# A change to a kernel

A Trainium2 kernel in raw Bass. Each change is traced through the code before it is run; then its result is given, and at the end why.

## The inputs

From the reference program:

~~~python
D_MODEL = 1024
BATCH = 1
SEQ = 256
DEPTH = 2
DEC_BATCH = 8
DEC_SEQ = 4
PAST_LEN = 2048
PAGE_SIZE = 128
N_A_LAYERS = DEPTH // 2
N_B_LAYERS = DEPTH - N_A_LAYERS
N_DENSE = (DEPTH + 1) // 2
N_MOE = DEPTH // 2
RW_HEAD_DIM = 64
RW_HEADS = D_MODEL // RW_HEAD_DIM
RW_LORA_DECAY = 64
RW_LORA_ICLR = 64
RW_LORA_GATE = 160
RW_GN_EPS = 64e-5
N_HEADS = 16
HEAD_DIM = D_MODEL // N_HEADS
N_KV_HEADS = 4
HEADS_PER_KV = N_HEADS // N_KV_HEADS
N_BRANCH = 3
CMP_BLOCK = 32
CMP_STRIDE = 16
CMP_RATIO = CMP_BLOCK // CMP_STRIDE
CMP_HIDDEN = HEAD_DIM
SLC_BLOCK = 64
SLC_TOP = 16
WINDOW = 512
SLC_QBLOCK = 64
WIN_QBLOCK = 128
ATTN_SCALE = HEAD_DIM ** -0.5
D_FF = 2816
N_EXPERTS = 8
TOP_K = 2
MOE_BLOCK = 128
RMS_EPS = 1e-6
kernel_name = 'rwkv7_yoco_nsa_moe_decode_step'
~~~

The reference program's inputs, by name, type and shape:

~~~text
x_prompt: float32 [1, 256, 1024]
x_sample: float32 [8, 4, 1024]
cache_cmp_kv: float32 [160, 128, 2, 4, 64]
cache_slc_kv: float32 [160, 128, 2, 4, 64]
state_win_kv: float32 [8, 512, 2, 4, 64]
state_wkv: float32 [1, 8, 16, 64, 64]
state_shift: float32 [1, 8, 1024]
page_table: int32 [8, 16]
norm_g: float32 [2, 2, 1024]
rw_mix: float32 [1, 6, 1024]
rw_vec: float32 [1, 7, 1024]
rw_w_rkv: float32 [1, 3, 1024, 1024]
rw_w_o: float32 [1, 1024, 1024]
rw_decay_w1: float32 [1, 1024, 64]
rw_decay_w2: float32 [1, 64, 1024]
rw_iclr_w1: float32 [1, 1024, 64]
rw_iclr_w2: float32 [1, 64, 1024]
rw_gate_w1: float32 [1, 1024, 160]
rw_gate_w2: float32 [1, 160, 1024]
ffn_w_gate: float32 [1, 1024, 2816]
ffn_w_up: float32 [1, 1024, 2816]
ffn_w_down: float32 [1, 2816, 1024]
moe_router: float32 [1, 1024, 8]
moe_w_gate: float32 [1, 8, 1024, 2816]
moe_w_up: float32 [1, 8, 1024, 2816]
moe_w_down: float32 [1, 8, 2816, 1024]
kv_norm_g: float32 [1024]
w_kv: float32 [1024, 1536]
k_norm_g: float32 [3, 64]
cmp_pe: float32 [2, 32, 64]
cmp_w1: float32 [2, 32, 64, 64]
cmp_w2: float32 [2, 64, 64]
w_qg: float32 [1, 1024, 1072]
q_norm_g: float32 [1, 64]
w_o: float32 [1, 1024, 1024]
~~~

## The kernel

This version passes the check below. Parts that the changes do not touch are left out, as marked.

~~~python
import math
from contextlib import ExitStack
import concourse.bass as bass
from concourse import mybir
ALU = mybir.AluOpType
ACT = mybir.ActivationFunctionType
F32 = mybir.dt.float32
I32 = mybir.dt.int32
AX = mybir.AxisListType.X
P = 128
D = 1024
DC = D // P
NP = 256
NB, DS = 8, 4
NS = NB * DS
NT = NP + NS
HD = 64
NH = D // HD
CH = 64
F_FF = 2816
FC = F_FF // P
NE = 8
# ... lines 23 to 50 left out
    def sb(self, name, shape, dt=F32, side="left"):
        return self.ctx.enter_context(self.nc.sbuf_tensor(f"{self.name}.{name}", shape, dt, side=side))
    def bank(self, name, shape=(P, 512)):
# ... lines 54 to 60 left out
def stage_load(nc, G, io):
    with Scope(nc, "load") as s:
# ... lines 63 to 69 left out
        bank = [s.bank(f"b{i}") for i in range(6)]
        with nc.Block() as block:
# ... lines 72 to 79 left out
            def _(act):
                rows = lambda name: io[name].rearrange("a i (c p) -> (a i c) p", p=P)
                for out, src in ((va[0:48, :], rows("rw_mix")), (va[48:104, :], rows("rw_vec")),
# ... lines 83 to 85 left out
                    act.dma_start(out, src).then_inc(vec_in, 16)
# ... lines 87 to 106 left out
            def _(pe):
# ... lines 108 to 122 left out
                nc.tensor.transpose(bank[5][:, 256:260], vc[:, :], G.ident[0:4, 0:4]).then_inc(turned, 1)
# ... lines 124 to 133 left out
def stage_norm(nc, G, name, gamma, xn, ahead, work, bank, keep=None):
    with Scope(nc, name) as s:
        sq, std, rstd = xn, work[:, 0], work[:, 1] if keep is None else keep[:, :]
        squared, summed, rooted, inv = (s.sem(x) for x in ("squared", "summed", "rooted", "inverted"))
# ... lines 138 to 155 left out
        def _(dve):
            dve.wait_ge(rooted, 1)
            nc.vector.reciprocal(rstd, std).then_inc(inv, 1)
            dve.wait_ge(inv, 1)
# ... lines 160 to 162 left out
def stage_rwkv_in(nc, G, R, io, idle):
    with Scope(nc, "rin") as s:
# ... lines 165 to 174 left out
        bank = [s.bank(f"b{i}") for i in range(8)]
# ... lines 176 to 194 left out
        with nc.Block() as block:
            @block.gpsimd
            def _(pool):
# ... lines 198 to 218 left out
                spare = G.level[:, 6, :]
                for l in range(6):
                    c(nc.gpsimd.tensor_tensor(G.level[:, l, :], G.level[:, l + 1, :], G.level[:, l, :], ALU.subtract))
                for l in range(6):
                    c(nc.gpsimd.tensor_tensor(spare, G.level[:, l, :], G.mask4[:, 0, :], ALU.mult))
                    if l:
                        c(nc.gpsimd.tensor_tensor(spare, G.level[:, l, :], spare, ALU.subtract))
# ... lines 226 to 231 stand in the diff
                load_rkv(sp, 2)
                sp.wait_ge(evac, 2)
                sp.dma_start(io["shift_prompt"][0], shrows[0:1, :]).then_inc(shdma, 16)
# ... lines 235 to 259 left out
            def _(pe):
# ... lines 261 to 266 left out
                def first(n, name, lo, m):
# ... lines 268 to 335 left out
def stage_derive(nc, G, R, W):
    with Scope(nc, "der") as s:
# ... lines 338 to 343 left out
        bank = [s.bank(f"b{i}") for i in range(8)]
        dchain, kk_raw, sq_ready, rk_ready = s.sem("dve_step"), s.sem("kk_raw"), s.sem("sq_ready"), s.sem("rk_ready")
        sums, clamped, rooted, inv = s.sem("sums"), s.sem("clamped"), s.sem("rooted"), s.sem("inverted")
# ... lines 347 to 349 left out
        W.rows = rows
        NV = NP // CH
        with nc.Block() as block:
            @block.vector
            def _(dve):
# ... lines 355 to 380 left out
                nc.vector.reciprocal(hs[:, 1, :], hs[:, 0, :]).then_inc(inv, 1)
# ... lines 382 to 430 left out
            def _(pe):
# ... lines 432 to 441 left out
                pe.wait_ge(inv, 1)
# ... lines 443 to 471 left out
PER_LEVEL = 7
def side_uses():
    uses = {}
# ... lines 475 to 499 stand in the diff
def stage_wkv(nc, G, R, W, io, outer):
    W.y, W.ys = outer.sb("y", [P, 2, D]), outer.sb("y_sample", [P, DS, HD])
    with Scope(nc, "wkv") as s:
# ... lines 503 to 512 stand in the diff
        side_mm, side_free = s.sem("side_products"), [s.sem(f"side_free{i}") for i in range(2)]
        first, u_mm, um, t_mm, t_ev, tt_mm, tt_ev = (s.sem(n) for n in (
            "first_level", "u_products", "u_masked", "inv_products", "inv_copied", "inv_t_products", "inv_t_copied"))
# ... lines 516 to 521 stand in the diff
        def filled(eng, key):
            eng.wait_ge(side_mm, uses[key] + 1)
        def emptied(eng, key):
            eng.wait_ge(side_free[uses[key] % 2], uses[key] // 2 + 1)
        def reserve(pe, key):
            if uses[key] >= 2:
                pe.wait_ge(side_free[uses[key] % 2], uses[key] // 2)
        def free(ins, key):
            ins.then_inc(side_free[uses[key] % 2], 1)
# ... lines 531 to 543 stand in the diff
                    for i in range(4):
                        last = nc.tensor.transpose(side_of(key)[:, P * i:P * i + P], W.ar[:, 4 * (m % 2) + i, 0, tile(m // 2)],
                                                   G.ident[:, :])
                    last.then_inc(side_mm, 1)
# ... lines 548 to 570 stand in the diff
                    if l >= 2:
# ... lines 572 to 583 stand in the diff
                    reserve(pe, key)
                    pe.wait_ge(tt_ev, 10 * m + 8 + st + 1)
                    emptied(pe, ("z", m))
# ... lines 587 to 612 stand in the diff
                    reserve(pe, key)
                    for i in range(4):
                        col = slice(P * (4 * (m % 2) + i), P * (4 * (m % 2) + i) + P)
                        last = nc.tensor.matmul(side_of(key)[:, P * i:P * i + P], Gt[rows, i, 0].rearrange("t q f -> t (q f)"),
                                                W.bht[rows, m // 2, col], start=True, stop=True)
                    last.then_inc(side_mm, 1)
                def state_add(m, j):
# ... lines 620 to 626 left out
                    last.then_inc(side_mm, 1)
                def state_step(ch):
                    for q in range(2):
# ... lines 630 to 633 left out
                        for m in (2 * (ch // 2), 2 * (ch // 2) + 1):
                            emptied(pe, ("m1", m, ch % 2))
                            if ch == 1:
                                emptied(pe, ("m2", m, 0))
                        for c in range(DC):
                            last = nc.tensor.matmul(side_of(key)[f, HD * c:HD * c + HD], M1[f, ch % 2, c, :], state(ch)[f, c, :],
                                                    start=True, stop=True)
                        last.then_inc(side_mm, 1)
                def state_output(ch):
                    for q in range(2):
# ... lines 644 to 656 stand in the diff
                    first_inverse(0, st)
                for m in range(4):
                    for l in range(1, 6):
# ... lines 660 to 664 left out
                        if m and l == 2:
                            state_map(m - 1, 0)
                            state_map(m - 1, 1)
# ... lines 668 to 687 stand in the diff
                            state_output(1)
                    if m < 3:
                        first_inverse(m + 1, 0)
# ... lines 691 to 707 left out
                for c in range(DC):
                    last = nc.tensor.transpose(t_bank[c // 4][0:HD, P * (c % 4):P * (c % 4) + P], state(4)[:, c, :], G.ident[:, :])
                last.then_inc(st_mm, 1)
# ... lines 711 to 717 stand in the diff
                def sample(n):
                    pair, k, x = n // 18, n % 18 // 2, n % 2
                    t, vs = pair // 2, slice(SQ * (2 * (pair % 2) + x), SQ * (2 * (pair % 2) + x) + SQ)
                    S, o = Ss[:, vs, :], tmp[:, x]
# ... lines 722 to 739 left out
                        last = op(S, S, o, ALU.add)
                    elif k == 7:
                        last = op(o, S, over_k(0, t), ALU.mult)
# ... lines 743 to 767 stand in the diff
                            emptied(dve, ("m2", m, j))
                    if ch > 1:
                        dve.wait_ge(s_ready, ch - 1)
                    step(op(S1[:, :, :], state(ch), W.wc[:, :, ch].unsqueeze(2).to_broadcast([P, DC, HD]), ALU.mult))
                    step(op(S1[:, :, :], S1[:, :, :], M2[:, ch % 2], ALU.add))
                    for q in range(2):
                        key, f = ("s", ch, q), slice(HD * q, HD * q + HD)
# ... lines 775 to 780 left out
                def state_output(ch):
                    rows = slice(CH * (ch % 2), CH * (ch % 2) + CH)
                    for m in (2 * (ch // 2), 2 * (ch // 2) + 1):
                        emptied(dve, ("y2", m))
                    for q in range(2):
                        key = ("y", ch, q)
# ... lines 787 to 818 stand in the diff
                            state_output(1)
                for n in range(20 * PER_LEVEL, SAMPLE_OPS):
                    sample(n)
# ... lines 822 to 824 left out
                    state_output(ch)
            @block.scalar
            def _(act):
# ... lines 828 to 838 stand in the diff
                def abar_and_z(m):
                    by_head = lambda key: side_of(key)[:, :].rearrange("p (h f) -> p h f", f=HD)
                    copy_side(("abar", m), AZ[:, :, 0, :], by_head(("abar", m)))
                    copy_side(("z", m), AZ[:, :, 1, :], by_head(("z", m)))
# ... lines 843 to 851 left out
                def diagonal(key, dst, m, j):
                    filled(act, key)
                    for q in range(2):
                        f = slice(HD * q, HD * q + HD)
                        src = side_of(key)[f, :].rearrange("p (c q v) -> p c q v", c=4, q=2)[:, :, q, :]
# ... lines 857 to 887 left out
                for half in range(2):
                    nc.scalar.copy(so[:, 512 * half:512 * half + 512], t_bank[half][0:HD, :]).then_inc(st_ev, 1)
            @block.sync
            def _(sp):
                sp.dma_start(Ss[:, :, :], io["state_wkv"][0].rearrange("b h v k -> (b h) v k")).then_inc(st_in, 16)
# ... lines 893 to 900 left out
                sp.dma_start(io["wkv_sample"][0].rearrange("b h v k -> (b h) v k"), Ss[:, :, :]).then_inc(st_out, 16)
def stage_rwkv_out(nc, G, R, W, io):
    with Scope(nc, "rout") as s:
# ... lines 904 to 906 left out
        bank = [s.bank(f"b{i}") for i in range(8)]
        wo_in, dchain, centred, squared = s.sem("wo_in"), s.sem("dve_step"), s.sem("centred"), s.sem("squared")
        var, rooted, normed, spread = s.sem("var"), s.sem("rooted"), s.sem("normed"), s.sem("rows_in")
        turned, zr, mm, ev = s.sem("turned"), s.sem("z_ready"), s.sem("products"), s.sem("added")
        y3 = W.y[:, :, :].rearrange("p a (h d) -> p (a h) d", d=HD)
        n1 = 2 * NH
        with nc.Block() as block:
# ... lines 914 to 921 left out
            def _(dve):
# ... lines 923 to 936 left out
                for n in range(5):
                    dve.wait_ge(turned, n + 1)
                    for c in range(4 if n < 4 else DC):
                        cc, p = (4 * (n % 2) + c, n // 2) if n < 4 else (c, 2)
# ... lines 941 to 958 left out
            def _(pe):
                pe.wait_ge(normed, 1)
                for n in range(4):
                    for c in range(4):
                        cc = 4 * (n % 2) + c
# ... lines 964 to 983 left out
def stage_ffn(nc, G, io):
    with Scope(nc, "ffn") as s:
# ... lines 986 to 988 left out
        W = s.sb("w", [P, RING, 2 * DC * GW])
        WH, WL = (s.sb(n, [P, 2, 2 * DC * GW], F32R) for n in ("w_hi", "w_lo"))
        HH, HL = (s.sb(n, [P, FC, NT], F32R) for n in ("hidden_hi", "hidden_lo"))
        silu_b, H = s.sb("silu", [P, 2, NT]), s.sb("hidden", [P, 2, NT])
        bank = [s.bank(f"b{i}") for i in range(8)]
# ... lines 994 to 1018 left out
        with nc.Block() as block:
# ... lines 1020 to 1025 left out
            def _(pe):
                pe.wait_ge(xlo, 1)
                for f in range(FC):
# ... lines 1029 to 1033 left out
                    hi, lo = (t.rearrange("p (x k n) -> p x k n", x=2, k=DC) for t in (WH[:, n % 2], WL[:, n % 2]))
# ... lines 1035 to 1041 left out
                for j in range(ND):
                    n = NG + j
                    pe.wait_ge(ready, n + 1)
                    hi, lo = (t[:, 0:size(n)].rearrange("p (k n) -> p k n", n=D) for t in (WH[:, n % 2], WL[:, n % 2]))
# ... lines 1046 to 1109 left out
def stage_kv(nc, G, K, io):
    with Scope(nc, "kv") as s:
# ... lines 1112 to 1115 left out
        bank = [s.bank(f"b{i}") for i in range(8)]
        w_in = [s.sem(f"w_in{i}") for i in range(2)]
        mm, ev, sqr, ss, root, inv, spread, normed = (s.sem(n) for n in (
# ... lines 1119 to 1129 left out
        with nc.Block() as block:
# ... lines 1131 to 1162 left out
            def _(pe):
# ... lines 1164 to 1177 left out
                pe.wait_ge(inv, 1)
# ... lines 1179 to 1208 left out
            def _(dve):
# ... lines 1210 to 1217 left out
                nc.vector.tensor_tensor(K.idx[:, :], K.idx[:, :], part[:, :].to_broadcast([P, NB]), ALU.add).then_inc(idx_made, 1)
                dve.wait_ge(root, 1)
                nc.vector.reciprocal(hs[:, 1, :], hs[:, 0, :]).then_inc(inv, 1)
# ... lines 1221 to 1241 left out
def stage_compress(nc, G, K, io):
    PAIRS = SUB // 2
    with Scope(nc, "cmp") as s:
        second_rows = s.sb("rows", [P, RW])
        Z = [K.Z0, second_rows]
        XT = s.sb("rows_t", [P, 2, PAIRS, 4, P])
        w1, w2, per = K.w1, K.w2, K.per
# ... lines 1249 to 1252 left out
        bank = [s.bank(f"b{i}") for i in range(8)]
# ... lines 1254 to 1262 left out
        with nc.Block() as block:
# ... lines 1264 to 1279 left out
            def _(pe):
                pe.wait_ge(K.cmp_in, 16 * 13)
                nc.tensor.transpose(bank[6][:, 0:2 * SUB], per[:, :], G.ident[0:2 * SUB, 0:2 * SUB]).then_inc(setup, 1)
# ... lines 1283 to 1289 left out
                def second(u):
# ... lines 1291 to 1364 left out
            def _(act):
                act.wait_ge(setup, 1)
                nc.scalar.copy(pet[:, :, :, :].rearrange("p x j i -> p (x j i)"), bank[6][:, 0:2 * SUB]).then_inc(biased, 1)
                def second(u):
# ... lines 1369 to 1478 left out
def load_query(sp, io, k, dst, arrived):
    rows = io["w_qg"][0, P * k:P * k + P, :]
    for gp in range(2):
        for g2 in range(2):
            lo = 512 * gp + 256 * g2
            sp.dma_start(dst[:, 4 * gp:4 * gp + 4, HD * g2:HD * g2 + HD],
                         rows[:, lo:lo + 256].rearrange("p (i d) -> p i d", d=HD)).then_inc(arrived, 16)
def stage_query(nc, G, K, Q, io):
    with Scope(nc, "qry") as s:
# ... lines 1488 to 1492 left out
        bank = [s.bank(f"b{i}") for i in range(8)]
        w_in, g_in = [K.wq_in, s.sem("w_in")], s.sem("gate_in")
        mm, ev, sqr, ss, root, inv, spread, normed = (s.sem(n) for n in (
# ... lines 1496 to 1503 left out
        with nc.Block() as block:
# ... lines 1505 to 1508 left out
            def _(pe):
# ... lines 1510 to 1528 left out
                pe.wait_ge(inv, 1)
# ... lines 1530 to 1579 left out
            def _(dve):
# ... lines 1581 to 1585 left out
                nc.vector.reciprocal(hs[:, 1, :], hs[:, 0, :]).then_inc(inv, 1)
# ... lines 1587 to 1593 left out
                for b in range(NB):
                    for gp in range(2):
                        for g2 in range(2):
                            f, lo = slice(HD * g2, HD * g2 + HD), 16 * g2
                            nc.vector.tensor_copy(Q.q2[f, 2 * b + gp, lo:lo + 16].rearrange("p (i t) -> p i t", t=DS),
                                                  Q.q[f, 4 * gp:4 * gp + 4, NP + DS * b:NP + DS * b + DS])
def stage_select(nc, G, K, Q, io):
    ROWS = 4 * 4 * DS
    with Scope(nc, "sel") as s:
        t4, tcol = s.sb("masks_by_t", [DS, 768]), s.sb("spread_t", [DS, P])
        rep = s.sb("spread_rows", [P, NB, P])
        p, st = s.sb("p", [ROWS, NB, NCMP]), s.sb("stats", [ROWS, 4, NB])
        pt, work, top = s.sb("p_t", [NCMP, 4, P]), s.sb("work", [P, NBLK]), s.sb("top", [P, 8])
        score, chosen = s.sb("score", [P, NBLK]), s.sb("chosen", [P, NBLK - 1])
        bank = [s.bank(f"b{i}") for i in range(8)]
# ... lines 1609 to 1612 left out
        with nc.Block() as block:
# ... lines 1614 to 1677 left out
            def _(dve):
# ... lines 1679 to 1701 left out
                src = score
                for r in range(TOP // 8):
                    step(nc.vector.max(top[:, :], src[:, :]))
                    step(nc.vector.match_replace(work[:, :], top[:, :], src[:, :], TAKEN))
                    src = work
# ... lines 1707 to 1709 left out
                for gp in range(2):
                    for g2 in range(2):
                        f = slice(HD * g2, HD * g2 + HD)
                        src = bank[6][f, :].rearrange("p (b x i t) -> p x i b t", b=NB, x=4, i=4)[:, 2 * gp + g2]
# ... lines 1714 to 1737 left out
def stage_sample(nc, G, K, Q, io):
    WR, HALF_KEYS = 4, PAST // 2
    with Scope(nc, "smp") as s:
        NZ = 3
        Z = [K.Z[:, 0], K.Z[:, 1], K.third[:, :]]
        wo = w_o_view(K)
        WK, WV = (s.sb(n, [P, 2, WR, 2 * P]) for n in ("win_key_rows", "win_value_rows"))
# ... lines 1745 to 1747 left out
        st, inv, tmp = s.sb("stats", [P, 12]), s.sb("inverse_sums", [P, 2]), s.sb("gated", [P, 2, 2, 16])
        o_rows = s.sb("o_rows", [P, 2, P])
        swap, both = s.sb("swap_halves", [P, P]), s.sb("both_halves", [P, P])
# ... lines 1751 to 1754 left out
        turned, sc, mx, other, nm, ex, sums, pn = (s.sem(n) for n in (
            "turned", "scores", "max_of_half", "max_of_other", "max_ready", "exps", "sums_of_half", "inverse_ready"))
# ... lines 1757 to 1764 left out
        def emptied(eng, *g):
            eng.wait_ge(ev[table[g][1]], table[g][2])
        def filled(eng, *g):
            eng.wait_ge(turned, order.index(g) + 1)
# ... lines 1769 to 1778 left out
        with nc.Block() as block:
# ... lines 1780 to 1787 left out
            def _(sp):
# ... lines 1789 to 1797 left out
                for gp in range(2):
                    for g2 in range(2):
                        lo = 512 * gp + 256 * g2
                        sp.dma_start(wo[HD * g2:HD * g2 + HD, 4 * gp:4 * gp + 4, :],
                                     io["w_o"][0, lo:lo + 256, :].rearrange("(i d) n -> d i n", d=HD)).then_inc(K.wo_in[gp], 16)
            @block.tensor
            def _(pe):
                def reserve(*g):
                    i = order.index(g)
                    if i >= 3:
                        emptied(pe, *order[i - 3])
                def turn_keys(b, k):
# ... lines 1810 to 1814 left out
                    for q in range(4):
                        r, gp = (4 * (k % 8) + q) // 2, q % 2
                        src = Z[b % NZ][:, 512 * r + P * gp:512 * r + P * gp + P] if k < 8 else WK[:, b % 2, r, P * gp:P * gp + P]
                        last = nc.tensor.transpose(bank_of("key", b, k)[:, P * q:P * q + P], src, G.ident[:, :])
                    last.then_inc(turned, 1)
                def scores(b):
# ... lines 1821 to 1823 left out
                    for k in range(2):
                        for h in range(2):
                            for gp in range(2):
                                lo = HALF_KEYS * h + 512 * k
# ... lines 1828 to 1854 left out
                    def tile(br, h, gp, j, m, v, start, stop):
                        rows = slice(32 * (2 * h + gp), 32 * (2 * h + gp) + 32)
                        return nc.tensor.matmul(O[rows, P * br:P * br + P], pt[0:m, j, rows], v, start=start, stop=stop)
# ... lines 1858 to 1935 left out
            def _(dve):
# ... lines 1937 to 1958 left out
                def inverse(b):
# ... lines 1960 to 1964 left out
                    nc.vector.reciprocal(inv[:, :], S[2][:, 290:292]).then_inc(pn, 1)
# ... lines 1966 to 1991 left out
                nc.vector.tensor_tensor(both[:, :], swap[:, :], G.ident[:, :], ALU.add).then_inc(setup, 1)
# ... lines 1993 to 2013 left out
        st = s.sb("stats", [P, 2, 2, 4, 6])
        free = K.wq[:, :, :, :].rearrange("p k j n -> p (k j n)")
# ... lines 2016 to 2018 left out
        sa, sb, turn_bank = ([s.bank(f"{n}{i}") for i in range(2)] for n in ("late", "early", "turned"))
# ... lines 2020 to 2157 left out
def stage_attn_out(nc, G, K, Q, io):
    with Scope(nc, "aout") as s:
        wo = w_o_view(K)
        bank = [s.bank(f"b{i}") for i in range(8)]
        w_in, mm, ev = K.wo_in, s.sem("products"), s.sem("added")
# ... lines 2163 to 2183 left out
def stage_route(nc, G, M, io):
    with Scope(nc, "route") as s:
        xn = s.sb("xn", [P, DC, NT])
        wr, lo, ex = s.sb("w_router", [P, DC, NE]), s.sb("logits", [P, 3, NE]), s.sb("exps", [P, 3, NE])
        above, tie, first = s.sb("above", [P, 3, NE, NE]), s.sb("tie", [P, 3, NE, NE]), s.sb("first", [P, NE, NE])
        rank, top, den = s.sb("rank", [P, 3, NE]), s.sb("top", [P, 3]), s.sb("sum", [P, 3])
        pick, pos, num = s.sb("pick", [P, 3, NE]), s.sb("pos", [P, 3, NE]), s.sb("slot_numbers", [P, P], I32)
        before = s.sb("before", [P, P])
        some = s.sb("some_more", [1, 1])
        more, acc = s.sb("more_blocks", [1, 2 * NE]), s.sb("blocks_so_far", [1, 2, 2 * NE])
        tok_i, row_i, zero = s.sb("token_numbers", [P, 3], I32), s.sb("token_row", [P, NT], I32), s.sb("zero_row", [1, D])
        rows_out, zeroed = s.sem("rows_out"), s.sem("zeroed")
        bank = [s.bank(f"b{i}") for i in range(8)]
# ... lines 2197 to 2204 left out
        with nc.Block() as block:
# ... lines 2206 to 2249 left out
            def _(act):
# ... lines 2251 to 2255 left out
                nc.scalar.activation(ex[:, :, :], lo[:, :, :], ACT.Exp).then_inc(exd, 1)
# ... lines 2257 to 2310 left out
RAW, HALF = 8, DC // 2
# ... lines 2312 to 2326 left out
        lo = P * HALF * unit[2]
# ... lines 2328 to 2335 left out
def stage_moe(nc, G, M, io):
    with Scope(nc, "moe") as s:
# ... lines 2338 to 2348 left out
        bank = [s.bank(f"b{i}") for i in range(8)]
# ... lines 2350 to 2359 left out
        with nc.Block() as block:
# ... lines 2361 to 2519 left out
            def _(dve):
                def less(out, x, high):
                    return nc.vector.tensor_tensor(out, x, high, ALU.subtract)
                def select(e):
                    if e >= 2:
                        dve.wait_ge(found, e - 1)
                    nc.vector.tensor_tensor(sel[:, e % 2], M.slots[:, :].unsqueeze(1).to_broadcast([P, 3, P]),
                                            M.slot[:, e, :].unsqueeze(2).to_broadcast([P, 3, P]), ALU.is_equal).then_inc(selected, 1)
# ... lines 2528 to 2603 left out
        bank = [s.bank(f"b{i}") for i in range(8)]
# ... lines 2605 to 2803 left out
        bank = [s.bank(f"b{i}") for i in range(6)]
# ... lines 2805 to 2814 left out
            def copy(n, f):
                t, m = n // 2, P if n < 4 else NS
                return f(rows[0:m, t, 512 * (n % 2):512 * (n % 2) + 512], bank[n][0:m, :])
# ... lines 2818 to 2849 left out
def build(nc, io):
    with Scope(nc, "g") as s:
        G = Bag()
        G.h = s.sb("h", [P, DC, NT])
        G.ident, G.ones, G.blk = (s.sb(n, [P, P]) for n in ("ident", "ones", "blk"))
        G.eps, G.gneps = s.sb("eps", [P, 1]), s.sb("gneps", [P, 1])
        G.pv = s.sb("pv", [P, NCOL])
        G.pages, G.pages_in = s.sb("pages", [P, NB], I32), s.sem("pages_in")
        with Scope(nc, "heads") as hd:
            G.head_of, G.to_head = hd.sb("head_of", [P, DC, NH], side="right"), hd.sb("to_head", [NH, DC, P], side="right")
            with Scope(nc, "masks") as s0:
                G.mask4 = s0.sb("mask_products", [P, 4, P], side="right")
                G.level = s0.sb("level", [P, 7, P], side="right")
# ... lines 2863 to 2868 left out
                        R.r, R.k, R.v, R.sg, R.a = (ri.sb(n, [P, DC, NT], side="right") for n in ("r", "k", "v", "sg", "a"))
                        stage_rwkv_in(nc, G, R, io, W.bonus)
                        W.ar, W.bt, W.kt = r.sb("ar", [P, DC, 2, NP]), r.sb("bt", [P, DC, NP]), r.sb("kt", [P, DC, NP])
                        W.vt, W.bht, W.kht = (r.sb(n, [P, 2, D]) for n in ("vt", "bht", "kht"))
# ... lines 2873 to 2877 left out
            with Scope(nc, "nsa") as n:
# ... lines 2879 to 2885 left out
                with Scope(nc, "cp") as c:
# ... lines 2887 to 2900 left out
                    K.Z, K.z_in = n.sb("rows_ab", [P, 2, RW], side="right"), [n.sem(f"rows_in{i}") for i in range(3)]
# ... lines 2902 to 2911 left out
            M.more, M.order = m.sb("runs", [1, 2 * NE + 1], I32), m.sb("blocks_before", [1, 2 * NE], I32)
# ... lines 2913 to 2933 left out
~~~

## The check

Each version is built for the chip and then run in the instruction-level simulator with its race detector on. The run must end, and the outputs must be finite and agree with the reference within bounds. A version can fail by a data race, a semaphore race, a deadlock, NaN or inf, wrong values, a read of memory that it has not written, or a refusal by the build. The simulator fills memory that was never written with NaN and refuses most reads of bytes that still belong to an earlier tile.

## Change 1, to the kernel above

~~~diff
--- before.py
+++ after.py
@@ -226,6 +226,11 @@
                     c(nc.gpsimd.tensor_tensor(G.level[:, l, :], G.ident[:, :], spare, ALU.subtract))
                 c(nc.gpsimd.tensor_tensor(G.mask4[:, 2, :], G.mask4[:, 0, :], G.mask4[:, 0, :], ALU.subtract))
                 c(nc.gpsimd.tensor_tensor(G.mask4[:, 2, :], G.mask4[:, 2, :], G.mask4[:, 0, :], ALU.subtract))
+                first, second = slice(0, CH), slice(CH, P)
+                nc.gpsimd.tensor_copy(G.mask4[second, :, first], G.mask4[second, :, second])
+                nc.gpsimd.tensor_copy(G.level[second, 0:6, first], G.level[second, 0:6, second])
+                nc.gpsimd.tensor_copy(G.level[first, 6, first], G.ident[first, first])
+                nc.gpsimd.tensor_copy(G.level[second, 6, first], G.ident[second, second])
             @block.sync
             def _(sp):
                 sp.wait_ge(done, READ["r"])
@@ -475,25 +480,23 @@
     def use(*names):
         for name in names:
             uses[name] = len(uses)
-    for i in range(8):
-        use(("fill", 0, i))
+    for y in range(2):
+        use(("fill", 0, y, 0), ("fill", 0, y, 1))
     use(("abar", 0), ("z", 0))
     for m in range(4):
         if m:
-            use(("h1", m - 1), ("y2", m - 1), ("m1", m - 1, 0), ("m1", m - 1, 1), ("m2", m - 1, 0), ("m2", m - 1, 1))
+            use(("h1", m - 1, 0), ("h1", m - 1, 1), ("y2", m - 1), ("m1", m - 1, 0), ("m1", m - 1, 1), ("m2", m - 1, 0), ("m2", m - 1, 1))
         if m < 3:
-            for i in range(6):
-                use(("fill", m + 1, i))
+            for y in range(2):
+                use(("fill", m + 1, y, 0), ("fill", m + 1, y, 1))
         if m == 2:
             use(("s", 1, 0), ("s", 1, 1))
-        if m < 3:
-            use(("fill", m + 1, 6), ("fill", m + 1, 7))
         if m == 2:
             use(("y", 1, 0), ("y", 1, 1))
         use(("g", m, 0), ("g", m, 1))
         if m < 3:
             use(("abar", m + 1), ("z", m + 1))
-    use(("h1", 3), ("y2", 3), ("m1", 3, 0), ("m1", 3, 1), ("m2", 3, 0), ("m2", 3, 1))
+    use(("h1", 3, 0), ("h1", 3, 1), ("y2", 3), ("m1", 3, 0), ("m1", 3, 1), ("m2", 3, 0), ("m2", 3, 1))
     for ch in (2, 3):
         use(("s", ch, 0), ("s", ch, 1), ("y", ch, 0), ("y", ch, 1))
     return uses
@@ -503,10 +506,10 @@
         M1, M2 = s.sb("m1", [P, 2, DC, HD]), s.sb("m2", [P, 2, DC, HD])
         Sab, S1 = s.sb("state", [P, 2, DC, HD]), s.sb("state_decayed", [P, DC, HD])
         Gt = s.sb("g", [P, 4, 2, 2, HD])
-        tt, T, U = s.sb("inv_t", [P, 2, 8, P]), s.sb("inv", [P, 2, 4, P]), s.sb("u", [P, 2, 4, P])
+        tt, T, U = s.sb("inv_t", [P, 2, 8, CH]), s.sb("inv", [P, 2, 4, CH]), s.sb("u", [P, 2, 4, CH])
         AZ = s.sb("a_and_z", [P, 8, 2, HD])
         tmp, sav = s.sb("outer", [P, 2, SQ, HD]), s.sb("sa_sample", [P, 2, SQ])
-        M, Ss = s.sb("products", [P, 2, 8, 4, P]), s.sb("state_sample", [P, HD, HD])
+        M, Ss = s.sb("products", [P, 2, 8, 4, CH]), s.sb("state_sample", [P, HD, HD], side="right")
         so = W.kht[0:HD, 0]
         u_bank, t_bank, tt_bank, side = ([s.bank(f"{n}{i}") for i in range(2)] for n in ("u", "t", "tt", "side"))
         uses = side_uses()
@@ -516,6 +519,7 @@
         dchain, sampled, s_ready = s.sem("dve_step"), s.sem("sample_ops"), s.sem("state_ready")
         st_mm, st_ev, st_in, st_out = s.sem("state_turned"), s.sem("state_copied"), s.sem("state_in"), W.st_out
         tile = lambda p: slice(P * p, P * p + P)
+        chunks = tuple(slice(CH * j, CH * j + CH) for j in range(2))
         state = lambda ch: M2[:, 0] if ch == 1 else Sab[:, ch % 2]
         def side_of(key):
             return side[uses[key] % 2]
@@ -531,13 +535,20 @@
         with nc.Block() as block:
             @block.tensor
             def _(pe):
-                def fill(m, i):
-                    key, p, c, q = ("fill", m, i), m // 2, 4 * (m % 2) + i // 2, i % 2
-                    reserve(pe, key)
-                    f = slice(HD * q, HD * q + HD)
-                    rhs = W.ar[f, c, :, tile(p)]
-                    nc.tensor.matmul(side_of(key)[:, 0:256], W.kt[f, c, tile(p)], rhs, start=True, stop=True)
-                    nc.tensor.matmul(side_of(key)[:, 256:512], W.bt[f, c, tile(p)], rhs, start=True, stop=True).then_inc(side_mm, 1)
+                def fill(m, y):
+                    for q in range(2):
+                        reserve(pe, ("fill", m, y, q))
+                    for n, src in enumerate((W.kt, W.bt)):
+                        for cc in range(2):
+                            for q in range(2):
+                                for j in range(2):
+                                    f, c = slice(HD * q, HD * q + HD), 4 * (m % 2) + 2 * y + cc
+                                    ts = slice(P * (m // 2) + CH * j, P * (m // 2) + CH * j + CH)
+                                    at = 256 * cc + P * n
+                                    o = side_of(("fill", m, y, q))[chunks[j], at:at + P].rearrange("s (a t) -> s a t", a=2)
+                                    last = nc.tensor.matmul(o, src[f, c, ts], W.ar[f, c, :, ts], start=True, stop=True)
+                                if n == 1 and cc == 1:
+                                    last.then_inc(side_mm, 1)
                 def abar(m):
                     key = ("abar", m)
                     reserve(pe, key)
@@ -548,23 +559,28 @@
                 def z(m):
                     key = ("z", m)
                     reserve(pe, key)
-                    emptied(pe, ("fill", m, 6))
-                    emptied(pe, ("fill", m, 7))
+                    for y in range(2):
+                        for q in range(2):
+                            emptied(pe, ("fill", m, y, q))
                     for i in range(8):
                         h = 8 * (m % 2) + i
-                        last = nc.tensor.matmul(side_of(key)[:, HD * i:HD * i + HD], M[:, m % 2, i, 0, :],
-                                                W.vt[:, m // 2, HD * h:HD * h + HD], start=True, stop=True)
+                        for r in chunks:
+                            last = nc.tensor.matmul(side_of(key)[r, HD * i:HD * i + HD], M[r, m % 2, i, 0, :],
+                                                    W.vt[r, m // 2, HD * h:HD * h + HD], start=True, stop=True)
                     last.then_inc(side_mm, 1)
                 def first_inverse(m, st):
                     pe.wait_ge(first, 2 * m + st + 1)
                     for h in range(4):
-                        last = nc.tensor.transpose(t_bank[st][:, P * h:P * h + P], tt[:, m % 2, 4 * st + h, :], G.ident[:, :])
+                        for r in chunks:
+                            last = nc.tensor.matmul(t_bank[st][r, CH * h:CH * h + CH], tt[r, m % 2, 4 * st + h, :],
+                                                    G.level[r, 6, 0:CH], start=True, stop=True)
                     last.then_inc(t_mm, 1)
                 def residue(m, l, st):
                     pe.wait_ge(t_ev, 10 * m + 2 * (l - 1) + st + 1)
                     for h in range(4):
-                        last = nc.tensor.matmul(u_bank[st][:, P * h:P * h + P], M[:, m % 2, 4 * st + h, 2, :], T[:, st, h, :],
-                                                start=True, stop=True)
+                        for r in chunks:
+                            last = nc.tensor.matmul(u_bank[st][r, CH * h:CH * h + CH], M[r, m % 2, 4 * st + h, 2, :],
+                                                    T[r, st, h, :], start=True, stop=True)
                     last.then_inc(u_mm, 1)
                 def deepen(m, l, st):
                     pe.wait_ge(um, 10 * m + 2 * (l - 1) + st + 1)
@@ -572,12 +588,14 @@
                         pe.wait_ge(tt_ev, 10 * m + 2 * (l - 2) + st + 1)
                     if l < 5:
                         for h in range(4):
-                            last = nc.tensor.matmul(t_bank[st][:, P * h:P * h + P], tt[:, m % 2, 4 * st + h, :], U[:, st, h, :],
-                                                    start=True, stop=True)
+                            for r in chunks:
+                                last = nc.tensor.matmul(t_bank[st][r, CH * h:CH * h + CH], tt[r, m % 2, 4 * st + h, :],
+                                                        U[r, st, h, :], start=True, stop=True)
                         last.then_inc(t_mm, 1)
                     for h in range(4):
-                        last = nc.tensor.matmul(tt_bank[st][:, P * h:P * h + P], U[:, st, h, :], tt[:, m % 2, 4 * st + h, :],
-                                                start=True, stop=True)
+                        for r in chunks:
+                            last = nc.tensor.matmul(tt_bank[st][r, CH * h:CH * h + CH], U[r, st, h, :],
+                                                    tt[r, m % 2, 4 * st + h, :], start=True, stop=True)
                     last.then_inc(tt_mm, 1)
                 def inverse_times(m, st):
                     key = ("g", m, st)
@@ -587,26 +605,33 @@
                     emptied(pe, ("abar", m))
                     o = side_of(key)[:, :].rearrange("p (c k q f) -> p c k q f", c=2, k=2, q=2)
                     for h in range(4):
-                        last = nc.tensor.matmul(o[:, h // 2, :, h % 2, :], tt[:, m % 2, 4 * st + h, :], AZ[:, 4 * st + h],
-                                                start=True, stop=True)
+                        for r in chunks:
+                            last = nc.tensor.matmul(o[r, h // 2, :, h % 2, :], tt[r, m % 2, 4 * st + h, :], AZ[r, 4 * st + h],
+                                                    start=True, stop=True)
                     last.then_inc(side_mm, 1)
                 def read_state(m):
-                    key = ("h1", m)
-                    reserve(pe, key)
+                    for j in range(2):
+                        reserve(pe, ("h1", m, j))
                     for st in range(2):
                         emptied(pe, ("g", m, st))
-                    for i in range(8):
-                        c, q = i // 2, i % 2
-                        last = nc.tensor.matmul(side_of(key)[HD * q:HD * q + HD, P * c:P * c + P], Gt[:, c, 0, q, :],
-                                                M[:, m % 2, i, 3, :], start=True, stop=True)
-                    last.then_inc(side_mm, 1)
+                    for c in range(4):
+                        for j, r in enumerate(chunks):
+                            for q in range(2):
+                                o = side_of(("h1", m, j))[HD * q:HD * q + HD, CH * c:CH * c + CH]
+                                last = nc.tensor.matmul(o, Gt[r, c, 0, q, :], M[r, m % 2, 2 * c + q, 3, :], start=True, stop=True)
+                            if c == 3:
+                                last.then_inc(side_mm, 1)
                 def own_output(m):
                     key = ("y2", m)
                     reserve(pe, key)
                     for i in range(8):
-                        o, h = side_of(key)[:, HD * i:HD * i + HD], 8 * (m % 2) + i
-                        nc.tensor.matmul(o, M[:, m % 2, i, 3, :], Gt[:, i // 2, 1, i % 2, :], start=True, stop=False)
-                        last = nc.tensor.matmul(o, M[:, m % 2, i, 1, :], W.vt[:, m // 2, HD * h:HD * h + HD], start=False, stop=True)
+                        h = 8 * (m % 2) + i
+                        for r in chunks:
+                            nc.tensor.matmul(side_of(key)[r, HD * i:HD * i + HD], M[r, m % 2, i, 3, :],
+                                             Gt[r, i // 2, 1, i % 2, :], start=True, stop=False)
+                        for r in chunks:
+                            last = nc.tensor.matmul(side_of(key)[r, HD * i:HD * i + HD], M[r, m % 2, i, 1, :],
+                                                    W.vt[r, m // 2, HD * h:HD * h + HD], start=False, stop=True)
                     last.then_inc(side_mm, 1)
                 def state_map(m, j):
                     key, rows = ("m1", m, j), slice(CH * j, CH * j + CH)
@@ -644,13 +669,14 @@
                         key, f = ("y", ch, q), slice(HD * q, HD * q + HD)
                         reserve(pe, key)
                         for m in (2 * (ch // 2), 2 * (ch // 2) + 1):
-                            emptied(pe, ("h1", m))
+                            for j in range(2):
+                                emptied(pe, ("h1", m, j))
                         for c in range(DC):
                             last = nc.tensor.matmul(side_of(key)[CH * (ch % 2):CH * (ch % 2) + CH, HD * c:HD * c + HD],
                                                     W.ar[f, c, 1, CH * ch:CH * ch + CH], state(ch)[f, c, :], start=True, stop=True)
                         last.then_inc(side_mm, 1)
-                for i in range(8):
-                    fill(0, i)
+                for y in range(2):
+                    fill(0, y)
                 abar(0)
                 z(0)
                 for st in range(2):
@@ -668,20 +694,10 @@
                         if m and l == 3:
                             state_add(m - 1, 0)
                             state_add(m - 1, 1)
-                        if m < 3 and l == 4:
-                            fill(m + 1, 2)
-                            fill(m + 1, 3)
-                        if m < 3 and l == 5:
-                            fill(m + 1, 6)
-                            fill(m + 1, 7)
                         for st in range(2):
                             deepen(m, l, st)
-                        if m < 3 and l == 3:
-                            fill(m + 1, 0)
-                            fill(m + 1, 1)
-                        if m < 3 and l == 4:
-                            fill(m + 1, 4)
-                            fill(m + 1, 5)
+                        if m < 3 and l in (3, 4):
+                            fill(m + 1, l - 3)
                         if m == 2 and l == 4:
                             state_step(1)
                         if m == 2 and l == 5:
@@ -711,7 +727,7 @@
             @block.vector
             def _(dve):
                 step = Chain(dve, dchain)
-                four = lambda m: m.unsqueeze(1).to_broadcast([P, 4, P])
+                four = lambda m: m.unsqueeze(1).to_broadcast([P, 4, CH])
                 over_k = lambda i, t: W.sv[:, i, t, :].unsqueeze(1).to_broadcast([P, SQ, HD])
                 over_v = lambda ap: ap.unsqueeze(2).to_broadcast([P, SQ, HD])
                 op = nc.vector.tensor_tensor
@@ -743,25 +759,28 @@
                     else:
                         last = nc.vector.reduce_sum(W.ys[:, t, vs], o, axis=AX)
                     last.then_inc(sampled, 1)
-                def mask_products(m, i):
-                    key = ("fill", m, i)
-                    filled(dve, key)
-                    free(op(M[:, m % 2, i].rearrange("p a t -> p (a t)"), side_of(key)[:, :],
-                            G.mask4[:, :, :].rearrange("p a t -> p (a t)"), ALU.mult), key)
+                def mask_products(m, y):
+                    for q in range(2):
+                        key = ("fill", m, y, q)
+                        filled(dve, key)
+                        free(op(M[:, m % 2, 4 * y + q:4 * y + 4:2], side_of(key)[:, :].rearrange("p (i a t) -> p i a t", i=2, a=4),
+                                G.mask4[:, :, 0:CH].unsqueeze(1).to_broadcast([P, 2, 4, CH]), ALU.mult), key)
                 def start_inverse(m, st):
                     at = M[:, m % 2, 4 * st:4 * st + 4, 2, :]
-                    emptied(dve, ("fill", m, 4 * st + 2))
-                    emptied(dve, ("fill", m, 4 * st + 3))
-                    step(op(at, at, four(G.ident[:, :]), ALU.add))
-                    op(tt[:, m % 2, 4 * st:4 * st + 4, :], at, four(G.level[:, 0, :]), ALU.mult).then_inc(first, 1)
+                    for q in range(2):
+                        emptied(dve, ("fill", m, st, q))
+                    step(op(at, at, four(G.level[:, 6, 0:CH]), ALU.add))
+                    op(tt[:, m % 2, 4 * st:4 * st + 4, :], at, four(G.level[:, 0, 0:CH]), ALU.mult).then_inc(first, 1)
                 def mask_residue(m, l, st):
                     dve.wait_ge(u_mm, 10 * m + 2 * (l - 1) + st + 1)
-                    op(U[:, st], u_bank[st][:, :].rearrange("p (h t) -> p h t", h=4), four(G.level[:, l, :]), ALU.mult).then_inc(um, 1)
+                    op(U[:, st], u_bank[st][:, 0:4 * CH].rearrange("p (h t) -> p h t", h=4), four(G.level[:, l, 0:CH]),
+                       ALU.mult).then_inc(um, 1)
                 def read_state(m):
-                    key = ("h1", m)
-                    filled(dve, key)
-                    r = W.ar[:, 4 * (m % 2):4 * (m % 2) + 4, 1, tile(m // 2)]
-                    free(op(r, r, side_of(key)[:, :].rearrange("p (c t) -> p c t", c=4), ALU.add), key)
+                    for j in range(2):
+                        key, lo = ("h1", m, j), P * (m // 2) + CH * j
+                        filled(dve, key)
+                        r = W.ar[:, 4 * (m % 2):4 * (m % 2) + 4, 1, lo:lo + CH]
+                        free(op(r, r, side_of(key)[:, 0:4 * CH].rearrange("p (c t) -> p c t", c=4), ALU.add), key)
                 def state_step(ch):
                     for m in (2 * (ch // 2), 2 * (ch // 2) + 1):
                         for j in range(2):
@@ -787,32 +806,21 @@
                         filled(dve, key)
                         y = W.y[rows, ch // 2, :].rearrange("t (c q v) -> t c q v", q=2, v=HD)[:, :, q, :]
                         free(op(y, y, side_of(key)[rows, :].rearrange("t (c v) -> t c v", c=DC), ALU.add), key)
-                for i in range(8):
-                    mask_products(0, i)
-                    if i % 4 == 3:
-                        start_inverse(0, i // 4)
+                for st in range(2):
+                    mask_products(0, st)
+                    start_inverse(0, st)
                 for m in range(4):
                     for l in range(1, 6):
                         for st in range(2):
                             mask_residue(m, l, st)
                         if m and l == 1:
                             read_state(m - 1)
-                        if m < 3 and l == 4:
-                            mask_products(m + 1, 2)
-                            mask_products(m + 1, 3)
-                            start_inverse(m + 1, 0)
-                        if m < 3 and l == 5:
-                            mask_products(m + 1, 6)
-                            mask_products(m + 1, 7)
-                            start_inverse(m + 1, 1)
+                        if m < 3 and l in (4, 5):
+                            start_inverse(m + 1, l - 4)
                         for n in range(PER_LEVEL):
                             sample(PER_LEVEL * (5 * m + l - 1) + n)
-                        if m < 3 and l == 3:
-                            mask_products(m + 1, 0)
-                            mask_products(m + 1, 1)
-                        if m < 3 and l == 4:
-                            mask_products(m + 1, 4)
-                            mask_products(m + 1, 5)
+                        if m < 3 and l in (3, 4):
+                            mask_products(m + 1, l - 3)
                         if m == 2 and l == 4:
                             state_step(1)
                         if m == 2 and l == 5:
@@ -828,11 +836,12 @@
                 def copy_inverse(m, l, st):
                     n = 10 * m + 2 * l + st + 1
                     act.wait_ge(t_mm, n)
-                    nc.scalar.copy(T[:, st].rearrange("p h t -> p (h t)"), t_bank[st][:, :]).then_inc(t_ev, 1)
+                    nc.scalar.copy(T[:, st].rearrange("p h t -> p (h t)"), t_bank[st][:, 0:4 * CH]).then_inc(t_ev, 1)
                 def copy_inverse_t(m, l, st):
                     n = 10 * m + 2 * (l - 1) + st + 1
                     act.wait_ge(tt_mm, n)
-                    nc.scalar.copy(tt[:, m % 2, 4 * st:4 * st + 4, :].rearrange("p h t -> p (h t)"), tt_bank[st][:, :]).then_inc(tt_ev, 1)
+                    nc.scalar.copy(tt[:, m % 2, 4 * st:4 * st + 4, :].rearrange("p h t -> p (h t)"),
+                                   tt_bank[st][:, 0:4 * CH]).then_inc(tt_ev, 1)
                 def copy_side(key, dst, src):
                     filled(act, key)
                     free(nc.scalar.copy(dst, src), key)
~~~

### Trace

1. Hunks in order.
   - `stage_rwkv_in`, Pool: four copies pack the second 64x64 diagonal block of `G.mask4` and `G.level[:, 0:6]` into columns 0..63, and put a packed identity in `G.level[:, 6, 0:64]`.
   - `side_uses`: fill keys become (m, y, q) and `h1` becomes (m, j).
   - Allocation: `tt`, `T`, `U`, `M` are 64 wide, and `Ss` goes to side="right".
   - `chunks` is added.
   - PE: `fill`, `z`, `first_inverse`, `residue`, `deepen`, `inverse_times`, `read_state`, `own_output` use 64-row tiles; `state_output` waits both `h1` keys; the fill schedule moves.
   - DVE: `four`, `mask_products`, `start_inverse`, `mask_residue`, `read_state`, and the schedule.
   - ACT: the two inverse copies read 256 columns.

2. Pool copies. Does any of the four read what an unwaited Pool op writes? Copy 1 reads `mask4[second, :, second]` and writes `[second, :, first]`, which are disjoint. Copy 2 does the same on levels 0..5. Copies 3 and 4 read `G.ident` and write level 6, the old `spare`. The earlier writes all go through `c(...)`. `start_inverse` shows the same style, `step(op(at, ...))` followed by a bare read of `at`, so such a chain waits after the op. The definition of `c` is left out. The copies touch disjoint bytes and each keeps its start partition (0 or 64), so here they need no order among themselves. Their only printed readers are in `stage_wkv`, several blocks later.

3. Values. The chunk is 64 and the tile 128, so the useful product is two diagonal blocks. Rows 0..63 already have their block in columns 0..63, and rows 64..127 receive theirs by copy. The builders of the masks are partly left out, but the new form needs only blocks within a chunk. Level 6 is overwritten after `spare` was last read, for l = 5, so nothing printed loses it.

4. Key numbers. m=0: fill 0..3, abar 4, z 5, fill(1) 6..9, g 10,11, abar 12, z 13. m=1: h1(0) 14,15, y2 16, m1 17,18, m2 19,20, fill(2) 21..24, g 25,26, abar 27, z 28. m=2: h1(1) 29,30, y2 31, m1 32,33, m2 34,35, fill(3) 36..39, s 40,41, y 42,43, g 44,45, abar 46, z 47. m=3: h1 48,49, y2 50, m1 51,52, m2 53,54, g 55,56. Tail h1 57,58 and on. Does PE issue in this order? `fill(m + 1, l - 3)` runs after `deepen` at l=3 and 4, state_map at l=2, state_add at l=3 before them. At m=2, `state_step(1)` follows fill(3,1) at l=4 and `state_output(1)` is at l=5. The counts match, except that the l=1 calls are left out; DVE places `read_state(m - 1)` there.

5. `fill` counts. Two keys are filled interleaved. Could `side_mm` rise for key 0 too early? The increment is only at n=1, cc=1, on the j=1 matmul: q=0 first, then q=1. After the q=0 increment only bank q=1 is written. The Trainium skill's tensor engine page says matmuls start and complete in program order, so `filled` at uses+1 is sound. `reserve` for both keys precedes all writes: fill(0,1) has keys 2,3 and waits for the frees of 0,1; fill(2,0) has 21,22 and waits for 19,20.

6. PSUM collisions. Do two row tiles write one bank and quadrant? In `fill` the row tile is q and the bank is the parity of the key, which differs for q=0 and q=1 (0/1, 21/22, 36/37). Reuse by the next fill waits for a free. In `read_state` the row tile is j, and keys (14,15), (29,30), (48,49), (57,58) differ in parity. In `z`, `first_inverse`, `residue`, `deepen`, `inverse_times` and `own_output`, row tile r writes only partitions r, so the shared bank is touched in different quadrants. The PSUM page of the Trainium skill reports the measured error for row tiles in one bank × quadrant, while the vendor guide it quotes speaks of the whole bank. This remains the residual risk.

7. Layout of `fill`. `at = 256 * cc + P * n`, with (a t) of 2x64: kt gives slots 0,1 and bt gives slots 2,3 of 256 columns per cc. The DVE view "(i a t)" with i=2, a=4 matches. The destination `4 * y + q:4 * y + 4:2` for y=1, q=1 is heads 5 and 7; the channel pair is 2y+cc, so the head is 4y+2cc+q = 5, 7. The three operands are [P, 2, 4, 64], three free dimensions, one of them in PSUM. This is legal for DVE.

8. Accumulation in `own_output`. For head i: start on r0, start on r1, add r0, add r1. Does the start on r1 clear r0's bits? `first_mm` clears the bank only in quadrants written; r1 covers quadrants 2 and 3, r0 covers 0 and 1. Head i+1 starts only after head i's adds. No partial sum is lost.

9. Products. `first_inverse` is tt^T times the identity of level 6, contraction 64, so it is a transpose. `residue` is M2^T T, `deepen` is tt^T U and U^T tt, all per chunk. `inverse_times` takes 64 rows of tt and AZ into [64, 2, 64]. `read_state` has lhsT `Gt[r, c, 0, q, :]` and rhs `M[r, m % 2, 2 * c + q, 3, :]`, output feature by time. DVE adds it at `lo = P * (m // 2) + CH * j`, for m=3, j=1 columns 192..255. Correct.

10. Buffer reuse. mask_products(m+1) writes `M[:, (m + 1) % 2]`, last read by `own_output(m-1)`. The wait for fill(m+1), e.g. `side_mm` ≥ 22, covers y2 at 16. start_inverse(m+1, 0) at l=4 needs fill(m+1,0), masked at l=3; start_inverse(m+1, 1) at l=5 needs y=1, masked at l=4. Heads 4st..4st+3 equal fill y=st. `tt` of the other parity was last read by inverse_times(m-1), earlier than the fill.

11. Deadlock. PE fill(m+1,1) at l=4 waits for DVE's l=3 mask_products. DVE reaches it after mask_residue(3), whose residue PE has issued already. s(1), keys 40,41, waits for 38,39, freed by DVE at l=4 before its own `state_step(1)`. g(0,*), 10,11, waits for 8,9, freed at l=4. fill(2,0) waits for the m2 copies, which follow state_add in the same level, as key 21 would have before. No cycle appears.

12. `fill(m+1)` reads `W.ar`, and DVE's read_state(m-1) adds into it. The channel half is equal, the tile differs ((m+1)//2 against (m-1)//2), so the bytes are disjoint. `state_output` waits for both `h1` keys before reading the changed r rows.

13. Space and `Ss`. `M` falls from 32 to 16 KiB, and `tt`, `T`, `U` halve; no growth. `Ss` is 16 KiB on the right. Its outgoing DMA signals `W.st_out`, which outlives the scope. Could a later right-side tensor overwrite it? The printed `stage_rwkv_in` outputs on the right precede it; the place where `W.st_out` is waited on and the tensors of `stage_rwkv_out` are left out. No printed right-side write falls between.

14. Weighing. No counted semaphore, bank or shape fails. The riskiest access is the interleaved two-bank `fill`, closed by `if n == 1 and cc == 1: last.then_inc(side_mm, 1)` with q choosing the bank. Smaller risks are diagonal row tiles sharing a bank and the unseen end of `Ss`'s DMA. The forecast is a pass.

Verdict before the run: it passes the check (chance of passing: 82 in 100).

### Result

The version passed the check. It also gave the right result on a Trainium2 chip.

## Why change 1 passed

A near version failed with a data race:

~~~text
PsumBankConflict: PSUM bank conflict (core 0): PE WRITE(wkv.side0) and the earlier PE WRITE(wkv.side0) both use PSUM bank 6, partitions 0-31, and nothing orders them: the earlier instruction is PE instruction #428 and engine PE is only synchronized with PE instructions through #427. PSUM collision: two Tensor Engine matmuls from different row tiles (stationary operands at SBUF partitions 0 and 64, tiling mode 64x64) write the same PSUM bank quadrant (partitions 0-63 and 0-63) without ordering. The PE array runs different row tiles of one tiling mode concurrently; on trn2 this is NRT error 1004 (PSUM_COLLISION) at 4 or more fp32 columns per matmul and silently wrong sums at 1-2 columns.
[cut]
~~~

From that version to this one (the hunks that bear on the fault; 6 others are left out):

~~~diff
--- before.py
+++ after.py
@@ -481,17 +481,15 @@
         for name in names:
             uses[name] = len(uses)
-    for x in range(4):
-        use(("fill", 0, x))
+    for y in range(2):
+        use(("fill", 0, y, 0), ("fill", 0, y, 1))
     use(("abar", 0), ("z", 0))
     for m in range(4):
         if m:
-            use(("h1", m - 1), ("y2", m - 1), ("m1", m - 1, 0), ("m1", m - 1, 1), ("m2", m - 1, 0), ("m2", m - 1, 1))
+            use(("h1", m - 1, 0), ("h1", m - 1, 1), ("y2", m - 1), ("m1", m - 1, 0), ("m1", m - 1, 1), ("m2", m - 1, 0), ("m2", m - 1, 1))
         if m < 3:
-            for x in range(3):
-                use(("fill", m + 1, x))
+            for y in range(2):
+                use(("fill", m + 1, y, 0), ("fill", m + 1, y, 1))
         if m == 2:
             use(("s", 1, 0), ("s", 1, 1))
-        if m < 3:
-            use(("fill", m + 1, 3))
         if m == 2:
             use(("y", 1, 0), ("y", 1, 1))
@@ -499,5 +497,5 @@
         if m < 3:
             use(("abar", m + 1), ("z", m + 1))
-    use(("h1", 3), ("y2", 3), ("m1", 3, 0), ("m1", 3, 1), ("m2", 3, 0), ("m2", 3, 1))
+    use(("h1", 3, 0), ("h1", 3, 1), ("y2", 3), ("m1", 3, 0), ("m1", 3, 1), ("m2", 3, 0), ("m2", 3, 1))
     for ch in (2, 3):
         use(("s", ch, 0), ("s", ch, 1), ("y", ch, 0), ("y", ch, 1))
@@ -538,14 +536,18 @@
             @block.tensor
             def _(pe):
-                def fill(m, x):
-                    key, c = ("fill", m, x), 4 * (m % 2) + x
-                    reserve(pe, key)
+                def fill(m, y):
+                    for q in range(2):
+                        reserve(pe, ("fill", m, y, q))
                     for n, src in enumerate((W.kt, W.bt)):
-                        for q in range(2):
-                            for j in range(2):
-                                f, ts = slice(HD * q, HD * q + HD), slice(P * (m // 2) + CH * j, P * (m // 2) + CH * j + CH)
-                                o = side_of(key)[chunks[j], 256 * q + P * n:256 * q + P * n + P].rearrange("s (a t) -> s a t", a=2)
-                                last = nc.tensor.matmul(o, src[f, c, ts], W.ar[f, c, :, ts], start=True, stop=True)
-                    last.then_inc(side_mm, 1)
+                        for cc in range(2):
+                            for q in range(2):
+                                for j in range(2):
+                                    f, c = slice(HD * q, HD * q + HD), 4 * (m % 2) + 2 * y + cc
+                                    ts = slice(P * (m // 2) + CH * j, P * (m // 2) + CH * j + CH)
+                                    at = 256 * cc + P * n
+                                    o = side_of(("fill", m, y, q))[chunks[j], at:at + P].rearrange("s (a t) -> s a t", a=2)
+                                    last = nc.tensor.matmul(o, src[f, c, ts], W.ar[f, c, :, ts], start=True, stop=True)
+                                if n == 1 and cc == 1:
+                                    last.then_inc(side_mm, 1)
                 def abar(m):
                     key = ("abar", m)
@@ -608,14 +611,15 @@
                     last.then_inc(side_mm, 1)
                 def read_state(m):
-                    key = ("h1", m)
-                    reserve(pe, key)
+                    for j in range(2):
+                        reserve(pe, ("h1", m, j))
                     for st in range(2):
                         emptied(pe, ("g", m, st))
-                    for i in range(8):
-                        c, q = i // 2, i % 2
+                    for c in range(4):
                         for j, r in enumerate(chunks):
-                            last = nc.tensor.matmul(side_of(key)[HD * q:HD * q + HD, P * c + CH * j:P * c + CH * j + CH],
-                                                    Gt[r, c, 0, q, :], M[r, m % 2, i, 3, :], start=True, stop=True)
-                    last.then_inc(side_mm, 1)
+                            for q in range(2):
+                                o = side_of(("h1", m, j))[HD * q:HD * q + HD, CH * c:CH * c + CH]
+                                last = nc.tensor.matmul(o, Gt[r, c, 0, q, :], M[r, m % 2, 2 * c + q, 3, :], start=True, stop=True)
+                            if c == 3:
+                                last.then_inc(side_mm, 1)
                 def own_output(m):
                     key = ("y2", m)
@@ -761,13 +760,14 @@
                         last = nc.vector.reduce_sum(W.ys[:, t, vs], o, axis=AX)
                     last.then_inc(sampled, 1)
-                def mask_products(m, x):
-                    key = ("fill", m, x)
-                    filled(dve, key)
-                    free(op(M[:, m % 2, 2 * x:2 * x + 2], side_of(key)[:, :].rearrange("p (i a t) -> p i a t", i=2, a=4),
-                            G.mask4[:, :, 0:CH].unsqueeze(1).to_broadcast([P, 2, 4, CH]), ALU.mult), key)
+                def mask_products(m, y):
+                    for q in range(2):
+                        key = ("fill", m, y, q)
+                        filled(dve, key)
+                        free(op(M[:, m % 2, 4 * y + q:4 * y + 4:2], side_of(key)[:, :].rearrange("p (i a t) -> p i a t", i=2, a=4),
+                                G.mask4[:, :, 0:CH].unsqueeze(1).to_broadcast([P, 2, 4, CH]), ALU.mult), key)
                 def start_inverse(m, st):
                     at = M[:, m % 2, 4 * st:4 * st + 4, 2, :]
-                    emptied(dve, ("fill", m, 2 * st))
-                    emptied(dve, ("fill", m, 2 * st + 1))
+                    for q in range(2):
+                        emptied(dve, ("fill", m, st, q))
                     step(op(at, at, four(G.level[:, 6, 0:CH]), ALU.add))
                     op(tt[:, m % 2, 4 * st:4 * st + 4, :], at, four(G.level[:, 0, 0:CH]), ALU.mult).then_inc(first, 1)
@@ -777,8 +777,9 @@
                        ALU.mult).then_inc(um, 1)
                 def read_state(m):
-                    key = ("h1", m)
-                    filled(dve, key)
-                    r = W.ar[:, 4 * (m % 2):4 * (m % 2) + 4, 1, tile(m // 2)]
-                    free(op(r, r, side_of(key)[:, :].rearrange("p (c t) -> p c t", c=4), ALU.add), key)
+                    for j in range(2):
+                        key, lo = ("h1", m, j), P * (m // 2) + CH * j
+                        filled(dve, key)
+                        r = W.ar[:, 4 * (m % 2):4 * (m % 2) + 4, 1, lo:lo + CH]
+                        free(op(r, r, side_of(key)[:, 0:4 * CH].rearrange("p (c t) -> p c t", c=4), ALU.add), key)
                 def state_step(ch):
                     for m in (2 * (ch // 2), 2 * (ch // 2) + 1):
~~~

The weak point is two row tiles meeting in one PSUM bank quadrant. In `fill` the stationary operand `src[f, c, ts]` starts at partition 0 or 64 by q, while the output partitions are `chunks[j]`, so q=0 and q=1 write the same partitions. `o = side_of(("fill", m, y, q))[chunks[j], at:at + P]` keeps them apart: the two keys are adjacent in `use(("fill", 0, y, 0), ("fill", 0, y, 1))`, and `side[uses[key] % 2]` gives them different banks. `read_state` does likewise with `("h1", m, j)`, since its row tile is j and its output partitions follow q.

The near version used one key per channel, `side_of(key)[chunks[j], 256 * q + P * n:...]`, with only the columns apart. Its message names `wkv.side0`, stationary partitions 0 and 64, and output partitions 0-63 twice. The pair is likely in `fill(0, 0)`, the first such site; the near `read_state`, with one `("h1", m)` bank, has the same shape.

Reuse of a bank by the other tile waits in `reserve`. In the other products that the change splits by `for r in chunks`, the row tile r also writes partitions r, so the quadrants differ. The rule stands in the message and in the PSUM page of the Trainium skill.

The trace in hindsight. The forecast was right. Step 6 decided it: it asked whether two row tiles write one bank and quadrant, and closed it by the parity of the keys, 0/1, 21/22, 36/37 for `fill` and 14/15, 29/30, 48/49, 57/58 for `h1`. Step 11 is false in "as key 21 would have before": in the old numbering 21 was `("z", 1)`; the first fill of m=2 was 28 and waited on 26. The absence of a cycle stands. Step 2 inferred the waits of `c` from another chain, its definition being left out, and step 13 left the end of the `Ss` DMA open. The pass settles both for the checker. The chip's right result answers step 6's doubt about diagonal row tiles sharing a bank in this kernel.

To carry over. When matmuls run on 64-row tiles, list for each product the stationary start partition and the output bank and partitions: tiles of one tiling mode with different row starts need different banks or quadrants, or a wait or an explicit drain between them, and different columns are not enough.
